# A change to a kernel

A Trainium2 kernel in raw Bass. Each change is traced through the code before it is run; then its result is given, and at the end why.

## The inputs

From the reference program:

~~~python
D_MODEL = 1024
BATCH = 1
SEQ = 512
DEPTH = 1
HEAD_DIM = 64
HEADS_PER_GROUP = D_MODEL // 2 // HEAD_DIM
ATTN_PATTERN = ((128, 1), (512, 4), (2048, 16))
N_ATTN_GROUPS = len(ATTN_PATTERN)
ATTN_WIDTH = HEADS_PER_GROUP * HEAD_DIM
QKV_GROUP_WIDTH = N_ATTN_GROUPS * ATTN_WIDTH
BLK = 128
SSM_WIDTH = D_MODEL // 2
SSM_GROUP = 16
SSM_GROUPS = SSM_WIDTH // SSM_GROUP
SSM_STATE = 64
DT_MIN = 1e-3
DT_MAX = 1e-1
D_FF = ((8 * D_MODEL + 3 * 256 - 1) // (3 * 256)) * 256
EPS = 1e-6
IN_COLS = 3 * QKV_GROUP_WIDTH + SSM_WIDTH + 2 * D_MODEL
SPLIT_POINTS = (QKV_GROUP_WIDTH, 2 * QKV_GROUP_WIDTH, 3 * QKV_GROUP_WIDTH,
                3 * QKV_GROUP_WIDTH + SSM_WIDTH, 3 * QKV_GROUP_WIDTH + SSM_WIDTH + D_MODEL)
kernel_name = "hybrid_gated_dilated_attn_s5_swiglu"
_drawn_inputs = setup_inputs
def setup_inputs(seed: int = 0) -> dict:
    key = jax.random.key(seed)
    ks = jax.random.split(key, 24)
    f32 = jnp.float32
    def normal(k, shape, scale):
        return jax.random.normal(k, shape, f32) * scale
    n_idx = jnp.arange(SSM_STATE, dtype=f32)
    return {
        "x": normal(ks[0], (BATCH, SEQ, D_MODEL), 1.0),
        "g_mix": 1.0 + normal(ks[1], (DEPTH, D_MODEL), 0.02),
        "w_in": normal(ks[2], (DEPTH, D_MODEL, IN_COLS), D_MODEL ** -0.5),
        "g_q": 1.0 + normal(ks[3], (DEPTH, HEAD_DIM), 0.02),
        "g_k": 1.0 + normal(ks[4], (DEPTH, HEAD_DIM), 0.02),
        "w_attn_proj": normal(ks[5], (DEPTH, ATTN_WIDTH, D_MODEL), ATTN_WIDTH ** -0.5),
        "lambda_re": -0.5 + normal(ks[6], (DEPTH, SSM_GROUPS, SSM_STATE), 0.01),
        "lambda_im": math.pi * n_idx + normal(ks[7], (DEPTH, SSM_GROUPS, SSM_STATE), 0.01),
        "log_dt": jax.random.uniform(ks[8], (DEPTH, SSM_GROUPS), f32, math.log(DT_MIN), math.log(DT_MAX)),
        "b_re": normal(ks[9], (DEPTH, SSM_GROUPS, SSM_STATE, SSM_GROUP), (2 * SSM_GROUP) ** -0.5),
        "b_im": normal(ks[10], (DEPTH, SSM_GROUPS, SSM_STATE, SSM_GROUP), (2 * SSM_GROUP) ** -0.5),
        "c_re": normal(ks[11], (DEPTH, SSM_GROUPS, SSM_GROUP, SSM_STATE), (2 * SSM_STATE) ** -0.5),
        "c_im": normal(ks[12], (DEPTH, SSM_GROUPS, SSM_GROUP, SSM_STATE), (2 * SSM_STATE) ** -0.5),
        "d_skip": normal(ks[13], (DEPTH, SSM_WIDTH), 1.0),
        "w_glu_a": normal(ks[14], (DEPTH, SSM_WIDTH, D_MODEL), SSM_WIDTH ** -0.5),
        "w_glu_b": normal(ks[15], (DEPTH, SSM_WIDTH, D_MODEL), SSM_WIDTH ** -0.5),
        "w_out": normal(ks[16], (DEPTH, D_MODEL, D_MODEL), D_MODEL ** -0.5),
        "g_ffn": 1.0 + normal(ks[17], (DEPTH, D_MODEL), 0.02),
        "w_ffn_gate": normal(ks[18], (DEPTH, D_MODEL, D_FF), D_MODEL ** -0.5),
        "w_ffn_up": normal(ks[19], (DEPTH, D_MODEL, D_FF), D_MODEL ** -0.5),
        "w_ffn_down": normal(ks[20], (DEPTH, D_FF, D_MODEL), D_FF ** -0.5),
    }
def setup_inputs(seed=0):
    import zlib
    import numpy as np
    out = dict(_drawn_inputs(seed))
    spreads = {}
    factors = {'g_mix': 8.0,
     'g_q': 8.0,
     'g_k': 8.0,
     'lambda_re': 64.0,
     'lambda_im': 39.088,
     'log_dt': 39.408,
     'b_re': 55.128,
     'b_im': 56.256,
     'c_re': 55.448,
     'c_im': 55.392,
     'g_ffn': 3.942}
    for name, (base, spread) in spreads.items():
        noise = np.random.default_rng([zlib.crc32(name.encode()), seed]).standard_normal(out[name].shape)
        drawn = base * np.exp(spread * noise) if base else spread * noise
        out[name] = __import__('jax').numpy.asarray(drawn.astype(out[name].dtype))
    for name, factor in factors.items():
        out[name] = (out[name] * factor).astype(out[name].dtype)
    return out
~~~

## The kernel

This version passes the check below. Parts that the changes do not touch are left out, as marked.

~~~python
from contextlib import ExitStack
import numpy as np
import concourse.bass as bass
from concourse import mybir
F32 = mybir.dt.float32
F32R = mybir.dt.float32r
ALU = mybir.AluOpType
ACT = mybir.ActivationFunctionType
AX_X = mybir.AxisListType.X
P = 128
SEQ = 512
DM = 1024
TB = SEQ // P
KT = DM // P
HD = 64
NPAIR = 4
AW = 512
FF = 2816
FT = FF // P
FB = FF // 256
EPS = 1e-6
NG = 32
NPR = NG // 2
CH = 16
CL = 8
NC = SEQ // CL
WRAW = 4
WSPL = 2
W_V0 = 0
W_U = W_V0 + 4
W_V1 = W_U + 4
W_QK = W_V1 + 4
W_V2 = W_QK + 24
W_GATE = W_V2 + 4
W_MIX = W_GATE + 16
W_OUT = W_MIX + 12
W_FFN = W_OUT + 8
W_DOWN = W_FFN + 4 * FB
W_END = W_DOWN + FT
TWO_PI = 6.283185307179586
# ... lines 41 to 43 left out
ROUND = 12582912.0
PI_BELOW = 3.1415925
NEG = -1.0e30
N_PARAMS = 3
PARAMS = 16 * N_PARAMS
SMALL = 3 + 2 * KT + CH + 4
def build(nc, t):
    with ExitStack() as ctx:
        sems = {}
        def sem(name):
            if name not in sems:
                sems[name] = ctx.enter_context(nc.semaphore(name))
            return sems[name]
        def sb(stack, name, shape, dt=F32):
            return stack.enter_context(nc.sbuf_tensor(name, shape, dt))
# ... lines 59 to 75 left out
        with nc.sbuf_tensor("early", [P, 34816], F32) as early:
            pass
        at = [0]
        def cut(arena, n, at=at):
            at[0] += n
            return arena[:, at[0] - n:at[0]]
        x_in_f = cut(early, TB * DM)
        zs = cut(early, 2 * TB * AW).rearrange("p (b m c) -> p b m c", b=2, m=TB)
        spare = cut(early, 2 * 2 * P)
        bc_f = cut(early, 4 * NPR * CH)
        ctr_f = bc_f[:, 0:2 * NPR * CH]
        bnat = bc_f[:, 2 * NPR * CH:4 * NPR * CH].rearrange("p (r q c) -> p r q c", r=2, q=NPR)
        bb_f = cut(early, 2 * (NPR + 1) * CH)
        m8row_f = cut(early, NPR * NC)
        aB_f = cut(early, 2 * NPR * CL * CH)
        ca = cut(early, 2 * NPR * (CL + 1) * CH).rearrange("p (r q k c) -> p r q k c", r=2, q=NPR, k=CL + 1)
        toep_f = cut(early, NG * CL * CH)
        rot_f = cut(early, 2 * NPR * NC)
        uc_f = cut(early, NG * NC)
        kall_f = cut(early, 1024)
        dadd = cut(early, 4 * CH).rearrange("p (g c) -> p g c", g=4)
# ... lines 97 to 103 left out
        xt = x_in_f.rearrange("p (k t) -> p k t", k=KT)
        sq = zs.rearrange("p b m c -> p (b m c)")
        uT = x_in_f[:, 0:4 * SEQ].rearrange("p (m x) -> p m x", m=4)
        w1T = x_in_f.rearrange("p (r q x) -> p r q x", r=2, q=NPR)
# ... lines 108 to 115 left out
        bb2 = toep_f[:, 2560:2560 + 2 * NPR * 2 * CH].rearrange("p (r q h c) -> p r q h c", r=2, q=NPR, h=2)
        xst = x_in_f.rearrange("p (r q h c) -> p r q h c", r=2, q=NPR, h=2)
        turned = [aB_f[:, n * 1024:(n + 1) * 1024] for n in range(4)]
        ygelu = rot_f
# ... lines 120 to 137 left out
        V_AT, V_STEP = 3072, 12544
        vt = [off(V_AT + b * V_STEP, 1536).rearrange("p (g n c) -> p g n c", g=3, n=TB) for b in range(2)]
        qT = off(4608, 1536).rearrange("p (g t) -> p g t", g=3)
        kT = off(6144, 1536).rearrange("p (g t) -> p g t", g=3)
        negs = off(7680, 1024).rearrange("p (b k) -> p b k", b=2)
        prob = off(8704, 1024).rearrange("p (b k) -> p b k", b=2)
        probT = off(9728, 2048).rearrange("p (b k) -> p b k", b=4)
        ost = [off(25344 + 32 * b, 32).rearrange("p (s n h e) -> p s n h e", s=2, n=TB, h=2) for b in range(2)]
        stats = off(25408, 128).rearrange("p (s n c) -> p s n c", s=2, n=TB)
        stats_nat = off(25536, 64).rearrange("p (n c) -> p n c", n=TB)
        yT_raw = off(11808, 2048).rearrange("p (m x) -> p m x", m=4)
        gate = off(17152, 8192).rearrange("p (m t) -> p m t", m=16)
        a_raw = off(0, 2048).rearrange("p (m t) -> p m t", m=4)
        a_tmp = off(2048, 2048).rearrange("p (m t) -> p m t", m=4)
        shares = off(4096, 4096).rearrange("p (i s t) -> p i s t", i=NPAIR, s=2)
        cmb = off(9728, 4 * 2 * 32).rearrange("p (x s n g) -> p x s n g", x=4, s=2, n=TB)
        shares_nat = off(9984, 64)
        shares_flat = off(10048, P)
        sgb = off(13856, 2048).rearrange("p (m t) -> p m t", m=4)
        x1 = off(0, 4096).rearrange("p (k t) -> p k t", k=KT)
        x1_sq = off(4096, 4096).rearrange("p (k t) -> p k t", k=KT)
        s_raw = off(8192, FT * SEQ).rearrange("p (m t) -> p m t", m=FT)
        sg = off(19456, 1024).rearrange("p (m t) -> p m t", m=2)
        y_out = off(4096, 4096).rearrange("p (k t) -> p k t", k=KT)
        ps = ctx.enter_context(nc.psum_tensor("ps", [P, 8, 512], F32))
        z_d = nc.dram_tensor("z_d", (9, SEQ, AW), F32, kind="Internal").ap()
        u_d = nc.dram_tensor("u_d", (NG * CH, CL, NC), F32, kind="Internal").ap()
        k_d = nc.dram_tensor("k_d", (NG, CH, CL * CH), F32, kind="Internal").ap()
        y_d = nc.dram_tensor("y_d", (NG * CH, CL, NC), F32, kind="Internal").ap()
        o_d = nc.dram_tensor("o_d", (SEQ, 4 * NPAIR), F32, kind="Internal").ap()
        w_d = nc.dram_tensor("w_d", (2, 2 * NPAIR, SEQ), F32, kind="Internal").ap()
        raw_landed = [sem(f"raw_landed{s}") for s in range(WRAW)]
        w_hi_done, w_lo_done = sem("w_hi_done"), sem("w_lo_done")
        gemm_steps = sem("gemm_steps")
        act_evac, dve_evac = sem("act_evac"), sem("dve_evac")
        misc_act, misc_dve = sem("misc_act"), sem("misc_dve")
        params_in = sem("params_in")
        xt_loaded = [sem(f"xt_loaded{n}") for n in range(TB)]
        gains_in, ident_in = sem("gains_in"), sem("ident_in")
        sq_done, sq_sum, norm_sums, norm_eps, norm_done = (
            sem("sq_done"), sem("sq_sum"), sem("norm_sums"), sem("norm_eps"), sem("norm_done"))
        norm_spread = sem("norm_spread")
        z_root, z_newton = sem("z_root"), sem("z_newton")
        zt_k_in, yT_in = sem("zt_k_in"), sem("yT_in")
        act_tab, dve_tab, pool_tab = sem("act_tab"), sem("dve_tab"), sem("pool_tab")
        hT_hi_done, hT_lo_done = sem("hT_hi_done"), sem("hT_lo_done")
        h2_hi_done, h2_lo_done, x1_squared, x1_added, x1_sums, norm2_eps, norm2_done, norm2_spread = (
            sem("h2_hi_done"), sem("h2_lo_done"), sem("x1_squared"), sem("x1_added"), sem("x1_sums"), sem("norm2_eps"),
            sem("norm2_done"), sem("norm2_spread"))
        ffn_evac, silu_done = sem("ffn_evac"), sem("silu_done")
        u_stored, uc_loaded = sem("u_stored"), sem("uc_loaded")
        z_stored, z_sq, z_sum, z_scaled, z_step = sem("z_stored"), sem("z_sq"), sem("z_sum"), sem("z_scaled"), sem("z_step")
        w1_filled, kall_done, kall_out = sem("w1_filled"), sem("kall_done"), sem("kall_out")
        k_stored, toep_in, xst_zeroed = sem("k_stored"), sem("toep_in"), sem("xst_zeroed")
        s_done, scan_step, xst_done, y_done = sem("s_done"), sem("scan_step"), sem("xst_done"), sem("y_done")
        y_stored, yT_hi_done, yT_lo_done = sem("y_stored"), sem("yT_hi_done"), sem("yT_lo_done")
        zt_qk_in, zt_v_in = sem("zt_qk_in"), sem("zt_v_in")
        qk_turned, scores_done, prob_done, prob_turned, o_done = (
            sem("qk_turned"), sem("scores_done"), sem("prob_done"), sem("prob_turned"), sem("o_done"))
        stats_done, stats_out, stats_in = sem("stats_done"), sem("stats_out"), sem("stats_in")
        cmb_dve, cmb_act, shares_done, shares_turned, shares_flat_done, shares_stored, spread_used, a_done, aT_hi_done, aT_lo_done = (
            sem("cmb_dve"), sem("cmb_act"), sem("shares_done"), sem("shares_turned"), sem("shares_flat_done"), sem("shares_stored"),
            sem("spread_used"), sem("a_done"),
            sem("aT_hi_done"), sem("aT_lo_done"))
        shares_spread = [sem(f"shares_spread{i}") for i in range(NPAIR)]
        glu_done, mix_mul, mix_done, mix_hi_done, mix_lo_done = (
            sem("glu_done"), sem("mix_mul"), sem("mix_done"), sem("mix_hi_done"), sem("mix_lo_done"))
        x1_in = sem("x1_in")
        s_raw_done, s_hi_done, s_lo_done = sem("mid_done"), sem("mid_hi_done"), sem("mid_lo_done")
        down_done, out_done, out_stored = sem("down_done"), sem("out_done"), sem("out_stored")
        MA_C, MA_W1, MA_K, MA_Y = 1, 5, 6, 10
        MD_W1, MD_S = 4, 5
        MA_PAIR, MD_PAIR = 11, 15
        MA_ATT, MD_ATT = MA_Y + NPAIR * MA_PAIR, MD_S + NPAIR * MD_PAIR
        def ma_probT(u):
            return 3 + u + 1
        def md_scores(u):
            return 3 + u + 1 + max(0, (u - 2) // 2)
        def md_out(n):
            return 3 + min(8, 2 * n + 4) + n + 1
        AE_U, DE_U = 0, 4
        AE_Z, DE_Z = AE_U + 18, DE_U + 18
        AE_G, DE_G = AE_Z + 16, DE_Z + 16
        AE_GLU, DE_GLU = AE_G + 8, DE_G + 8
        DE_MIX = DE_GLU + 8
        DE_OUT = DE_MIX + 8
        def wait_apart(eng, *waits):
            values = [eng.to_reg(value) for _, value in waits]
            eng.wait_ge(params_in, PARAMS)
            for (s, _), value in zip(waits, values):
                eng.wait_ge(s, value)
        def store_z(eng, sec, par):
            eng.dma_start(z_d[bass.ds(sec, 1)].rearrange("s (m p) c -> p (s m) c", p=P),
                          zs[:, bass.ds(par, 1)].rearrange("p b m c -> p (b m) c")).then_inc(z_stored, 16)
        TAB = {}
        ctx.enter_context(nc.allow_non_contiguous_dma(reason="small parameters"))
        block = ctx.enter_context(nc.Block())
        def in_cols(cc):
            return lambda j, h: t["w_in"][bass.ds((2 * j + h) * P, P), bass.ds(cc * 512, 512)]
        def cols(w, c):
            return lambda j, h: w[(2 * j + h) * P:(2 * j + h + 1) * P, c * 512:(c + 1) * 512]
        @block.sync
        def _(sp):
            def load(w, j, src, slot=None):
                if not (isinstance(w, int) and w < WRAW):
                    sp.wait_ge(w_lo_done, w - WRAW + 1)
                for h in range(2):
                    sp.dma_start(w_raw[:, j % WRAW, h * 512:(h + 1) * 512], src(j, h)).then_inc(raw_landed[j % WRAW], 16)
# ... lines 246 to 251 left out
            sp.dma_start(ident[:, :], t["ident"]).then_inc(ident_in, 16)
            pin(bc_f, t["bc"])
            pin(masks[:, :], t["masks"])
            for j in range(4):
                load(W_U + j, j, in_cols(9))
            sp.wait_ge(act_evac, AE_U + 2)
            sp.wait_ge(dve_evac, 2)
            store_z(sp, 6, 0)
            for j in range(4):
                load(W_V1 + j, j, in_cols(7))
            sp.wait_ge(dve_evac, DE_U + 2)
            sp.dma_start(u_d.rearrange("(m p) j c -> p m (j c)", p=P), uT).then_inc(u_stored, 16)
            load(W_QK, 0, in_cols(0))
            sp.wait_ge(u_stored, 16)
            ug = u_d.rearrange("(g h) j c -> h g j c", h=CH)
            for j in range(CL):
                sp.dma_start(uc[(CL - 1 - j) * CH:(CL - j) * CH], ug[:, :, j, :]).then_inc(uc_loaded, 16)
            for j in range(1, 4):
                load(W_QK + j, j, in_cols(0))
            sp.wait_ge(act_evac, AE_U + 4)
            sp.wait_ge(dve_evac, DE_U + 4)
            store_z(sp, 7, 1)
            with sp.Fori(1, 6) as c:
                for j in range(4):
                    load(W_QK + 4 * c + j, j, in_cols(c))
            for j in range(4):
                load(W_V2 + j, j, in_cols(8))
            for j in range(4):
                load(W_GATE + j, j, in_cols(10))
            def load_rows(sec, dst, i, done):
                src = z_d[sec][:, bass.ds(i * P, P)]
                if sec % 3 == 0:
                    sp.dma_start(dst.rearrange("p (n c) -> p n c", n=TB), src.rearrange("(n p) c -> p n c", p=P)
                                 ).then_inc(done, 16)
                else:
                    v = src.rearrange("(m a b) c -> a m b c", a=4, b=4)
                    for b in range(4):
                        sp.dma_start(dst[:, b * P:(b + 1) * P], v[:, :, b]).then_inc(done, 16)
            def load_pair(i, sections):
                for s in sections:
                    load_rows(s, off(s * 512, 512), i, zt_qk_in if s < 4 else zt_k_in)
            def load_values(i):
                for g in range(3):
                    load_rows(6 + g, late[:, bass.ds((i % 2) * V_STEP + (V_AT + g * 512), 512)], i, zt_v_in)
            sp.wait_ge(z_stored, 16 * 7)
            load_pair(0, range(4))
            sp.wait_ge(z_stored, 16 * 8)
            load_pair(0, (4, 5))
            sp.wait_ge(act_evac, AE_Z)
            sp.wait_ge(dve_evac, DE_Z)
            store_z(sp, 8, 0)
            sp.wait_ge(z_stored, 16 * 9)
            load_values(0)
            sp.wait_ge(y_stored, 16 * CL)
            with sp.Fori(1, NPAIR) as i:
                load(W_GATE + 4 * i, 0, in_cols(i + 10))
                sp.wait_ge(qk_turned, 6 * i)
                load_pair(i, range(6))
                load(W_GATE + 4 * i + 1, 1, in_cols(i + 10))
                sp.wait_ge(o_done, 4 * i - 3)
                load_values(i)
                for j in range(2, 4):
                    load(W_GATE + 4 * i + j, j, in_cols(i + 10))
            w = W_MIX
            for mat, c in (("b", 0), ("a", 0), ("b", 1), ("a", 1), ("p", 0), ("p", 1)):
                src = t[{"b": "w_glu_b", "a": "w_glu_a", "p": "w_attn_proj"}[mat]]
                for j in range(2):
                    sp.wait_ge(w_lo_done, w - WRAW + 1)
                    for h in range(2):
                        sp.dma_start(w_raw[:, w % WRAW, h * 512:(h + 1) * 512],
                                     cols(src, c)(j, h)).then_inc(raw_landed[w % WRAW], 16)
                    w += 1
            for c in range(2):
                for j in range(4):
                    load(W_OUT + 4 * c + j, j, cols(t["w_out"], c))
                if c == 0:
                    sp.wait_ge(aT_lo_done, 4)
                    sp.dma_start(x1, t["xt"]).then_inc(x1_in, 16)
            with sp.Fori(0, FB) as f:
                for j in range(4):
                    sp.wait_ge(w_lo_done, W_FFN - WRAW + 1 + j + 4 * f)
                    for h, name in enumerate(("w_ffn_gate", "w_ffn_up")):
                        sp.dma_start(w_raw[:, j, h * 512:(h + 1) * 512].rearrange("p (k c) -> p k c", k=2),
                                     t[name][2 * j * P:(2 * j + 2) * P, bass.ds(f * 256, 256)]
                                     .rearrange("(k p) c -> p k c", p=P)).then_inc(raw_landed[j], 16)
            def down(w, j, row):
                sp.wait_ge(w_lo_done, w - WRAW + 1)
                for h in range(2):
                    sp.dma_start(w_raw[:, j, h * 512:(h + 1) * 512],
                                 t["w_ffn_down"][bass.ds(row * P, P), h * 512:(h + 1) * 512]).then_inc(raw_landed[j], 16)
            with sp.Fori(0, FT // 4) as q:
                for j in range(4):
                    down(W_DOWN + j + 4 * q, j, q * 4 + j)
            for j in range(FT % 4):
                down(W_DOWN + FT // 4 * 4 + j, j, FT // 4 * 4 + j)
            for m in range(KT):
                sp.wait_ge(out_done, m + 1)
                sp.dma_start(t["out"][m * P:(m + 1) * P, :], y_out[:, m]).then_inc(out_stored, 16)
            sp.wait_ge(out_stored, 16 * KT)
        @block.gpsimd
        def _(pool):
            n_tab = [0]
            def tab(ins):
                n_tab[0] += 1
                ins.then_inc(pool_tab, 1)
                pool.wait_ge(pool_tab, n_tab[0])
            def tt(out, a, b, op):
                tab(pool.tensor_tensor(out, a, b, op))
            def cmul(out_r, out_i, ar, ai, br, bi, tmp):
                tt(out_r, ar, br, ALU.mult)
                tt(tmp, ai, bi, ALU.mult)
                tt(out_r, out_r, tmp, ALU.subtract)
                tt(out_i, ar, bi, ALU.mult)
                tt(tmp, ai, br, ALU.mult)
                tt(out_i, out_i, tmp, ALU.add)
# ... lines 367 to 424 left out
            n = 1
            while n < NC:
                by = lambda a: a.unsqueeze(2).to_broadcast([P, NPR, n])
                cmul(rot[:, 0, :, n:2 * n], rot[:, 1, :, n:2 * n], rot[:, 0, :, 0:n], rot[:, 1, :, 0:n],
# ... lines 429 to 432 left out
                n *= 2
            tab(pool.tensor_copy(m8row, sv[M8].unsqueeze(2).to_broadcast([P, NPR, NC])))
            tab(pool.memset(m8row[:, :, 0:1], 0.0))
            TAB["all"] = n_tab[0]
# ... lines 437 to 446 left out
            pool.wait_ge(s_done, 1)
            pool.memset(xst, 0.0).then_inc(xst_zeroed, 1)
            pool.wait_ge(misc_act, MA_Y)
            for i in range(CL):
# ... lines 451 to 463 left out
            for c in range(2):
                for m in range(4):
                    pool.wait_ge(dve_evac, DE_G + 4 * c + m + 1)
                    g = gate[:, 8 + 4 * c + m]
                    pool.tensor_tensor(g, g, sgb[:, m], ALU.mult).then_inc(glu_done, 1)
# ... lines 469 to 476 left out
        def rounder(act):
            def hi(w, j):
                act.wait_ge(raw_landed[j % WRAW], (w - j % WRAW) // WRAW * 32 + 32 if isinstance(w, int)
                            else 8 * (w - j % WRAW) + 32)
                if not (isinstance(w, int) and w < WSPL):
                    act.wait_ge(gemm_steps, 4 * w - 4)
                nc.scalar.activation(w_hi[:, j % WSPL], w_raw[:, j % WRAW], ACT.Copy).then_inc(w_hi_done, 1)
            return hi
        def subtracter(dve):
            def lo(w, j):
                dve.wait_ge(w_hi_done, w + 1)
                nc.vector.tensor_tensor(w_lo[:, j % WSPL], w_raw[:, j % WRAW], w_hi[:, j % WSPL].bitcast(F32),
                                        ALU.subtract).then_inc(w_lo_done, 1)
            return lo
        @block.scalar
        def _(act):
            hi = rounder(act)
            def evac(out, m, w_last, func=ACT.Copy):
                act.wait_ge(gemm_steps, 4 * w_last + m + 1)
                nc.scalar.activation(out, ps[:, m], func).then_inc(act_evac, 1)
            def evac_rows(out, m, w_last):
                act.wait_ge(gemm_steps, 4 * w_last + m + 1)
                nc.scalar.activation(out, ps[:, m], ACT.Copy, scale=norm_row[:, m:m + 1]).then_inc(act_evac, 1)
            def squares(half):
                nc.scalar.activation(sq[:, half * 2048:half * 2048 + 2048], x_in_f[:, half * 2048:half * 2048 + 2048],
                                     ACT.Square).then_inc(sq_done, 1)
# ... lines 503 to 523 left out
            act.wait_ge(norm_done, 1)
            for m in (0, 2):
                evac_rows(zs[:, 0, m], m, W_V0 + 3)
            for j in range(1, 5):
                hi(W_U + j, j)
            def z_squares(c):
                act.wait_ge(act_evac, AE_Z - 12 + 2 * c)
                act.wait_ge(dve_evac, DE_Z - 12 + 2 * c)
                if not isinstance(c, int) or c > 0:
                    wait_apart(act, (z_sum, c))
                zc = zs[:, bass.ds(c % 2, 1)].rearrange("p b m c -> p (b m c)")
                nc.scalar.activation(zsq[:, 0:2048], zc, ACT.Square).then_inc(z_sq, 1)
            def z_roots(c):
                wait_apart(act, (z_sum, c + 1))
                nc.scalar.activation(z_r, z_r, ACT.Sqrt).then_inc(z_root, 1)
            def z_leaves(c):
                wait_apart(act, (z_stored, 16 * c + 32), (z_scaled, c + 1))
                store_z(act, c, c % 2)
            def z_chunk(w0, c, first):
                hi(w0 + 4 * c + 1, 1)
                if not first:
                    z_squares(c - 1)
                hi(w0 + 4 * c + 2, 2)
                hi(w0 + 4 * c + 3, 3)
                if not first:
                    z_roots(c - 1)
                hi(w0 + 4 * c + 4, 4)
                if first:
                    act.wait_ge(z_stored, 16)
                else:
                    z_leaves(c - 1)
                for m in (0, 2):
                    evac_rows(zs[:, bass.ds(c % 2, 1), m].rearrange("p b c -> p (b c)"), m, w0 + 4 * c + 3)
            for j in range(1, 5):
                hi(W_V1 + j, j)
            for m in (0, 2):
                evac_rows(zs[:, 1, m], m, W_V1 + 3)
            z_chunk(W_QK, 0, True)
            z_chunk(W_QK, 1, False)
            act.wait_ge(uc_loaded, 16 * CL)
            for f in (0, 2, 4, 6):
                act.wait_ge(w1_filled, f + 1)
                nc.scalar.activation(w1T[:, f // 4, f % 4 * 4:f % 4 * 4 + 4].rearrange("p q x -> p (q x)"),
                                     ps[:, 4 + f % 4], ACT.Copy).then_inc(misc_act, 1)
            act.wait_ge(kall_done, 1)
            nc.scalar.activation(kall_f[:, 0:512], ps[:, 4], ACT.Copy).then_inc(misc_act, 1)
            with act.Fori(2, 7) as c:
                z_chunk(W_QK, c, False)
            by_group = ygelu.rearrange("p (q h c) -> p q h c", q=NPR, h=2)
            for b in range(4):
                act.wait_ge(y_done, 1 + max(0, b - 1))
                if b < 2:
                    nc.scalar.activation(by_group[:, 0:8, b], ps[:, 4 + b].rearrange("p (q c) -> p q c", q=8),
                                         ACT.Gelu_apprx_tanh).then_inc(misc_act, 1)
                else:
                    nc.scalar.activation(ygelu[:, b * 512:(b + 1) * 512], ps[:, 4 + b], ACT.Gelu_apprx_tanh
                                         ).then_inc(misc_act, 1)
            with act.Fori(0, NPAIR // 2) as i2:
                for b in range(2):
                    i = i2 * 2 + b
                    hi(W_GATE + 1 + 4 * i, 1)
                    for g in range(3):
                        act.wait_ge(qk_turned, 6 * i + g + 1)
                        nc.scalar.activation(qT[:, g], ps[:, 4 + g], ACT.Copy, scale=gqk[:, 2:3]).then_inc(misc_act, 1)
                    for u in range(9):
                        if u < 8:
                            act.wait_ge(misc_dve, MD_S + md_scores(u) + MD_PAIR * i)
                            n, h = u // 2, u % 2
                            if u >= 2:
                                act.wait_ge(prob_turned, 8 * i + u - 1)
                            k0 = 0 if n else P
                            nc.scalar.activation(prob[:, u % 2, k0:256], negs[:, u % 2, k0:256], ACT.Exp, scale=-1.0,
                                                 bias=ost[b][:, 0, n, h, 0:1],
                                                 accum_out=ost[b][:, 0, n, h, 1:2])
                            nc.scalar.activation(prob[:, u % 2, 256:512], negs[:, u % 2, 256:512], ACT.Exp, scale=-1.0,
                                                 bias=ost[b][:, 1, n, h, 0:1],
                                                 accum_out=ost[b][:, 1, n, h, 1:2]).then_inc(prob_done, 1)
                        if u == 5:
                            act.wait_ge(yT_in, 32)
                            nc.scalar.activation(yT_hi[:, bass.ds(i, 1)].rearrange("p m (c i) -> p (m c) i", i=CL),
                                                 yT_raw[:, bass.ds(i, 1)].rearrange("p m (i c) -> p (m c) i", i=CL),
                                                 ACT.Copy).then_inc(yT_hi_done, 1)
                        if u >= 1:
                            v = u - 1
                            k0 = 0 if v // 2 else P
                            act.wait_ge(prob_turned, 8 * i + v + 1)
                            if v >= 4:
                                act.wait_ge(o_done, 4 * i + v // 2 - 1)
                            nc.scalar.activation(probT[:, v % 4, k0:512], ps[:, 6, k0:512], ACT.Copy).then_inc(misc_act, 1)
                        if u in (1, 4, 7):
                            hi(W_GATE + u // 3 + 2 + 4 * i, u // 3 + 2)
                    for m in range(4):
                        g = gate[:, bass.ds(i * 4 + m, 1)].rearrange("p b c -> p (b c)")
                        act.wait_ge(dve_evac, DE_Z + m + 1 + 4 * i)
                        nc.scalar.activation(g, g, ACT.Sigmoid).then_inc(act_evac, 1)
            w = W_MIX
            hi(w + 1, w + 1)
# ... lines 621 to 655 left out
            def second_row(k):
                act.wait_ge(dve_evac, DE_MIX + k + 1)
                nc.scalar.activation(h2_hi[:, k], x1[:, k], ACT.Copy, scale=gffnT[:, k:k + 1]).then_inc(h2_hi_done, 1)
                nc.scalar.activation(x1_sq[:, k], x1[:, k], ACT.Square).then_inc(x1_squared, 1)
# ... lines 660 to 670 left out
            def silus(f, first=1):
                for j in range(first, 5):
                    hi(W_FFN + j + 4 * f, j)
                for m in range(2):
                    act.wait_ge(ffn_evac, 4 * f + m + 1)
                    nc.scalar.activation(sg[:, m], sg[:, m], ACT.Silu).then_inc(silu_done, 1)
            def mid_hi(row, j, q):
                act.wait_ge(gemm_steps, 4 * (W_DOWN + j - 1) + 4 * q if isinstance(q, int) else 4 * (W_DOWN + j - 1) + 4 * q)
                nc.scalar.activation(hT_hi[:, j % 2], s_raw[:, bass.ds(row, 1)].rearrange("p b c -> p (b c)"),
                                     ACT.Copy).then_inc(s_hi_done, 1)
# ... lines 681 to 694 left out
        def _(dve):
            lo = subtracter(dve)
            V = nc.vector
            n_tab = [0]
            def tab(ins):
                n_tab[0] += 1
                ins.then_inc(dve_tab, 1)
                dve.wait_ge(dve_tab, n_tab[0])
            def evac_rows(out, m, w_last):
                dve.wait_ge(gemm_steps, 4 * w_last + m + 1)
                V.tensor_scalar(out, ps[:, m], norm_row[:, m:m + 1], None, ALU.mult).then_inc(dve_evac, 1)
            dve.wait_ge(gains_in, 16)
            for j in range(4):
# ... lines 708 to 737 left out
            for m in (1, 3):
                evac_rows(zs[:, 0, m], m, W_V0 + 3)
            dve.wait_ge(norm_spread, 1)
            V.tensor_copy(norm_all[:, :], ps[:, 7]).then_inc(norm_eps, 1)
# ... lines 742 to 744 left out
            for m in range(4):
# ... lines 746 to 748 left out
                V.tensor_tensor(uT[:, m].rearrange("p (j c) -> p j c", j=CL),
                                ps[:, 4 + m].rearrange("p (c j) -> p j c", j=CL),
                                norm_all[:, :].rearrange("p (c j) -> p j c", j=CL), ALU.mult).then_inc(dve_evac, 1)
            for j in range(2, 5):
                lo(W_V1 + j, j)
            for m in (1, 3):
                evac_rows(zs[:, 1, m], m, W_V1 + 3)
            def z_sums(c):
                dve.wait_ge(z_sq, c + 1)
                V.tensor_reduce(z_ss, zsq[:, 0:2048].rearrange("p (g e) -> p g e", e=HD), AX_X, ALU.add).then_inc(z_step, 1)
                dve.wait_ge(z_step, 2 * c + 1)
                V.tensor_scalar(z_ss, z_ss, 1.0 / HD, EPS, ALU.mult, ALU.add).then_inc(z_step, 1)
                dve.wait_ge(z_step, 2 * c + 2)
                V.reciprocal(z_r, z_ss).then_inc(z_sum, 1)
            def z_scale(c):
                zh = zs[:, bass.ds(c % 2, 1)].rearrange("p b m (g e) -> p (b m g) e", e=HD)
                wait_apart(dve, (z_root, c + 1))
                V.tensor_tensor(z_t, z_r, z_r, ALU.mult).then_inc(z_newton, 1)
                dve.wait_ge(z_newton, 4 * c + 1)
                V.tensor_tensor(z_t, z_t, z_ss, ALU.mult).then_inc(z_newton, 1)
                dve.wait_ge(z_newton, 4 * c + 2)
                V.tensor_scalar(z_t, z_t, -0.5, 1.5, ALU.mult, ALU.add).then_inc(z_newton, 1)
                dve.wait_ge(z_newton, 4 * c + 3)
                V.tensor_tensor(z_r, z_r, z_t, ALU.mult).then_inc(z_newton, 1)
                dve.wait_ge(z_newton, 4 * c + 4)
                V.tensor_tensor(zh, zh, z_r.unsqueeze(2).to_broadcast([P, 32, HD]), ALU.mult).then_inc(z_scaled, 1)
            def z_chunk(c, first=False, also=()):
                lo(W_QK + 4 * c + 1, 1)
                for step in also[0:1]:
                    step()
                lo(W_QK + 4 * c + 2, 2)
                if not first:
                    z_sums(c - 1)
                lo(W_QK + 4 * c + 3, 3)
                for step in also[2:3]:
                    step()
                if not first:
                    z_scale(c - 1)
                lo(W_QK + 4 * c + 4, 4)
                for step in also[1:2]:
                    step()
                dve.wait_ge(z_stored, 16 * c + 16)
                for m in (1, 3):
                    evac_rows(zs[:, bass.ds(c % 2, 1), m].rearrange("p b c -> p (b c)"), m, W_QK + 4 * c + 3)
            z_chunk(0, True)
            z_chunk(1)
# ... lines 795 to 806 left out
            def scan(ins, sync=True):
                n_scan[0] += 1
                ins.then_inc(scan_step, 1)
                if sync:
                    dve.wait_ge(scan_step, n_scan[0])
# ... lines 812 to 816 left out
            grid = lambda a: a.rearrange("p (q c) -> p q c", q=NPR)
            cut_c = lambda a: grid(a)[:, :, 0:NC - 1]
            def to_states(r, half_step, op):
                for h in range(2):
                    rows = slice(64 * h, 64 * h + 64)
                    ins = V.tensor_tensor(xst[rows, r, :, h, 1:NC], cut_c(turned[r])[rows], cut_c(tmp)[rows], op)
                    if r == 0 or h == 0:
                        half_step(ins)
                    else:
                        ins.then_inc(xst_done, 1)
            def turn_re():
                dve.wait_ge(s_done, 1)
                dve.wait_ge(pool_tab, TAB["all"])
                dve.wait_ge(k_stored, 64)
                scan(V.tensor_tensor(zr, s_re, r_re, ALU.mult), False)
                scan(V.tensor_tensor(tmp, s_im, r_im, ALU.mult))
                scan(V.tensor_tensor(zr, zr, tmp, ALU.add))
            def turn_im():
                scan(V.tensor_tensor(zi, s_im, r_re, ALU.mult), False)
                V.tensor_tensor(tmp, s_re, r_im, ALU.mult).then_inc(misc_dve, 1)
                dve.wait_ge(misc_dve, MD_S)
                dve.wait_ge(scan_step, n_scan[0])
                scan(V.tensor_tensor(zi, zi, tmp, ALU.subtract))
            def scan_re():
                scan(V.tensor_tensor_scan(yr, m8row_f, zr, 0.0, ALU.mult, ALU.add))
            def scan_im():
                scan(V.tensor_tensor_scan(yi, m8row_f, zi, 0.0, ALU.mult, ALU.add))
            def back_re():
                dve.wait_ge(xst_zeroed, 1)
                scan(V.tensor_tensor(cut_c(zr), cut_c(yr), cut_c(r_re), ALU.mult), False)
                scan(V.tensor_tensor(cut_c(tmp), cut_c(yi), cut_c(r_im), ALU.mult))
                to_states(0, scan, ALU.subtract)
            def back_im():
                scan(V.tensor_tensor(cut_c(zi), cut_c(yi), cut_c(r_re), ALU.mult), False)
                scan(V.tensor_tensor(cut_c(tmp), cut_c(yr), cut_c(r_im), ALU.mult))
                to_states(1, scan, ALU.add)
# ... lines 853 to 855 left out
            def add_o(i, n):
                V.tensor_copy(o_sum[:, bass.ds(2 * i, 1), n * P:(n + 1) * P].rearrange("p b t -> p (b t)"), ps[:, 7, 0:P])
                V.tensor_copy(o_sum[:, bass.ds(2 * i + 1, 1)].rearrange("p o (x y b) -> p (o b) y x", y=4, b=4)[:, n],
                              ps[:, 7, P:2 * P].rearrange("p (y x) -> p y x", y=4)).then_inc(misc_dve, 1)
            with dve.Fori(0, NPAIR // 2) as i2:
                for b in range(2):
# ... lines 862 to 892 left out
                    for m in range(4):
                        dve.wait_ge(gemm_steps, 4 * (W_GATE + 3) + m + 1 + 16 * i)
                        V.tensor_tensor(gate[:, bass.ds(i * 4 + m, 1)].rearrange("p b c -> p (b c)"), ps[:, m],
                                        norm_all[:, :], ALU.mult).then_inc(dve_evac, 1)
            n_cmb = [0]
            def step(ins, sync=True):
                n_cmb[0] += 1
                ins.then_inc(cmb_dve, 1)
                if sync:
                    dve.wait_ge(cmb_dve, n_cmb[0])
# ... lines 903 to 916 left out
            def combined(i):
                dve.wait_ge(shares_spread[i], 32)
                V.tensor_tensor(a_raw[:, i], o_sum[:, 2 * i], shares[:, i, 0], ALU.mult)
                V.tensor_tensor(a_tmp[:, i], o_sum[:, 2 * i + 1], shares[:, i, 1], ALU.mult).then_inc(spread_used, 1)
                dve.wait_ge(spread_used, i + 1)
                V.tensor_tensor(a_raw[:, i], a_raw[:, i], a_tmp[:, i], ALU.add).then_inc(a_done, 1)
            def gated(c, w):
                for m in range(4):
                    dve.wait_ge(gemm_steps, 4 * (w + 3) + m + 1)
                    dve.wait_ge(act_evac, AE_G + 4 * c + m + 1)
                    V.tensor_tensor(sgb[:, m], sgb[:, m], ps[:, m], ALU.mult).then_inc(dve_evac, 1)
            w = W_MIX
            for j in range(1, 4):
# ... lines 930 to 948 left out
            for c in range(2):
                lo(w + 1, w + 1)
                lo(w + 2, w + 2)
                for m in range(4):
                    dve.wait_ge(gemm_steps, 4 * (w + 1) + m + 1)
                    ga = gate[:, 4 * c + m]
                    V.tensor_tensor(ga, ga, ps[:, m], ALU.mult).then_inc(dve_evac, 1)
                    dve.wait_ge(dve_evac, DE_GLU + 4 * c + m + 1)
                    dve.wait_ge(glu_done, 4 * c + m + 1)
                    V.tensor_tensor(ga, ga, gate[:, 8 + 4 * c + m], ALU.add).then_inc(mix_done, 1)
# ... lines 959 to 963 left out
            def second_lo(k):
                dve.wait_ge(h2_hi_done, k + 1)
                V.scalar_tensor_tensor(out=h2_lo[:, k], in0=x1[:, k], scalar=gffnT[:, k:k + 1], in1=h2_hi[:, k].bitcast(F32),
                                       op0=ALU.mult, op1=ALU.subtract).then_inc(h2_lo_done, 1)
            def residual(c):
                for m in range(4):
                    dve.wait_ge(gemm_steps, 4 * (W_OUT + 4 * c + 3) + m + 1)
                    V.tensor_tensor(x1[:, 4 * c + m], x1[:, 4 * c + m], ps[:, 4 * c + m], ALU.add).then_inc(dve_evac, 1)
            for j in range(1, 5):
                lo(W_OUT + j, j)
# ... lines 974 to 986 left out
            def swiglu(f):
                for m in range(4):
                    dve.wait_ge(gemm_steps, 4 * (W_FFN + 3) + m + 1 + 16 * f)
                    out = sg[:, m] if m < 2 else s_raw[:, bass.ds(f * 2 + m - 2, 1)].rearrange("p b c -> p (b c)")
                    V.tensor_tensor(out, ps[:, m], norm_all[:, :], ALU.mult).then_inc(ffn_evac, 1)
                for m in range(2):
                    dve.wait_ge(silu_done, 2 * f + m + 1)
                    dve.wait_ge(ffn_evac, 4 * f + m + 3)
                    s_at = s_raw[:, bass.ds(f * 2 + m, 1)].rearrange("p b c -> p (b c)")
                    V.tensor_tensor(s_at, s_at, sg[:, m], ALU.mult).then_inc(s_raw_done, 1)
# ... lines 997 to 1006 left out
            def columns_done(f):
                for j in range(1, 5):
                    lo(W_FFN + j + 4 * f, j)
                swiglu(f)
            def mid_lo(row, j):
                dve.wait_ge(s_hi_done, row + 1)
                V.tensor_tensor(hT_lo[:, j % 2], s_raw[:, bass.ds(row, 1)].rearrange("p b c -> p (b c)"),
                                hT_hi[:, j % 2].bitcast(F32), ALU.subtract).then_inc(s_lo_done, 1)
# ... lines 1015 to 1029 left out
        def _(pe):
            T = nc.tensor
# ... lines 1032 to 1046 left out
            def by_token(acts, j):
                return lambda m, h, w, a: (acts[a][:, 2 * j + h, m * P:(m + 1) * P], w)
            def by_feature(acts, j):
                return lambda m, h, w, a: (w[:, m * P:(m + 1) * P], acts[a][:, 2 * j + h, :])
            def columns(w0, n, how, acts, bank_free, ready=None, bank0=0):
                for j in range(n):
                    jj = j if not isinstance(w0, int) else w0 + j
                    yield from products(w0 + j, jj, j == 0, j == n - 1, how(acts, j), bank_free,
                                        ready and (lambda m, j=j: ready(j, m)), bank0)
            def split_rows(done, base):
                def ready(j, m):
                    if m == 0:
                        pe.wait_ge(done, base + 2 * j + 2)
                return ready
            def run(gen):
                for _ in gen:
                    pass
            h_acts, y_acts, a_acts = (hT_hi, hT_lo), (yT_hi, yT_lo), (aT_hi, aT_lo)
            def gained_rows(j, m):
                if m == 0:
                    pe.wait_ge(hT_lo_done, 2 * j + 2)
# ... lines 1068 to 1081 left out
            def sums_read(m):
                if m >= 2:
                    pe.wait_ge(norm_eps, m - 1)
            run(columns(W_U, 4, by_feature, h_acts, sums_read, None, 4))
            def alternating(a0, d0):
                def free(m):
                    pe.wait_ge(act_evac if m % 2 == 0 else dve_evac, (a0 if m % 2 == 0 else d0) + m // 2 + 1)
                return free
            run(columns(W_V1, 4, by_token, h_acts, alternating(0, 0)))
            with pe.Fori(0, 2) as c:
                run(columns(W_QK + 4 * c, 4, by_token, h_acts, alternating(AE_U + 2 + 2 * c, DE_U + 2 + 2 * c)))
            pe.wait_ge(pool_tab, TAB["ca"])
            pe.wait_ge(misc_act, MA_C)
            pe.wait_ge(dve_evac, DE_U + 2)
            for f in range(8):
                if f >= 4:
                    pe.wait_ge(misc_act if f % 2 == 0 else misc_dve, (MA_C if f % 2 == 0 else 0) + (f - 4) // 2 + 1)
                for x in range(4):
                    ins = T.transpose(ps[:, 4 + f % 4, x * P:(x + 1) * P],
                                      aB[:, f // 4, f % 4 * 4 + x].rearrange("p k c -> p (k c)"), ident[:, :])
                ins.then_inc(w1_filled, 1)
            pe.wait_ge(misc_act, MA_C + 3)
            for q in range(NPR):
                for r in range(2):
                    ins = T.matmul(ps[32 * (q % 4):32 * (q % 4) + 32, 4, q // 4 * P:(q // 4 + 1) * P],
                                   bb2[:, r, q].rearrange("p h c -> p (h c)"),
                                   ca[:, r, q, 0:CL].rearrange("p k c -> p (k c)"), start=r == 0, stop=r == 1)
            ins.then_inc(kall_done, 1)
            with pe.Fori(2, 4) as c:
                run(columns(W_QK + 4 * c, 4, by_token, h_acts, alternating(AE_U + 2 + 2 * c, DE_U + 2 + 2 * c)))
            pe.wait_ge(uc_loaded, 16 * CL)
            pe.wait_ge(misc_act, MA_K)
            pe.wait_ge(misc_dve, MD_W1)
            for r in range(2):
                for q in range(NPR):
                    for h in range(2):
                        ins = T.matmul(ps[64 * h:64 * h + 64, 4 + 2 * r + q // 8, q % 8 * NC:(q % 8 + 1) * NC],
                                       w1T[:, r, q, 64 * h:64 * h + 64], uc[:, 2 * q + h], start=True, stop=True)
            ins.then_inc(s_done, 1)
            with pe.Fori(4, 7) as c:
                run(columns(W_QK + 4 * c, 4, by_token, h_acts, alternating(AE_U + 2 + 2 * c, DE_U + 2 + 2 * c)))
            pe.wait_ge(xst_done, 1)
            pe.wait_ge(toep_in, 16 * CL)
            def y_at(q, h):
                return (4 + h, q * NC) if q < 8 else (4 + q // 4, (q % 4 * 2 + h) * NC)
            def from_kernel(q):
                for h in range(2):
                    bank, at = y_at(q, h)
                    for c in range(2):
                        ins = T.matmul(ps[64 * c:64 * c + 64, bank, at:at + NC], toep[:, 2 * q + h, 64 * c:64 * c + 64],
                                       uc[:, 2 * q + h], start=False, stop=True, skip_group_check=True)
                return ins
            def out_rows(r, q):
                return ca[:, r, q, 1:CL + 1].rearrange("p k c -> p (k c)")
            for q in range(8):
                for r in range(2):
                    for c in range(2):
                        for h in range(2):
                            T.matmul(ps[64 * c:64 * c + 64, 4 + h, q * NC:(q + 1) * NC],
                                     out_rows(r, q)[64 * h:64 * h + 64, 64 * c:64 * c + 64],
                                     xst[64 * h:64 * h + 64, r, q, h], start=r == 0, stop=r == 1)
            for q in range(8):
                ins = from_kernel(q)
            ins.then_inc(y_done, 1)
            for b in (2, 3):
                for q in range(4 * b, 4 * b + 4):
                    at = q % 4 * 2 * NC
                    for r in range(2):
                        T.matmul(ps[:, 4 + b, at:at + 2 * NC], out_rows(r, q), xst[:, r, q].rearrange("p h c -> p (h c)"),
                                 start=r == 0, stop=r == 1)
                for q in range(4 * b, 4 * b + 4):
                    ins = from_kernel(q)
                ins.then_inc(y_done, 1)
            def scores(i, n):
                heads = (slice(0, 64), slice(64, 128))
                k0 = 0 if n else P
                q = slice(n * P, (n + 1) * P)
                for h in range(2):
                    if n:
                        pe.wait_ge(misc_dve, MD_S + md_scores(2 * n - 2 + h) + MD_PAIR * i)
                    T.matmul(ps[:, 4 + h, k0:256], qT[heads[h], 0, q], kT[heads[h], 0, n * P - P + k0:n * P + P],
                             start=True, stop=True)
                for g in (1, 2):
                    for h in range(2):
                        ins = T.matmul(ps[:, 4 + h, (g + 1) * P:(g + 2) * P], qT[heads[h], g, q], kT[heads[h], g, q],
                                       start=True, stop=True)
                        if g == 2:
                            ins.then_inc(scores_done, 1)
            def turn_prob(i, u):
                pe.wait_ge(prob_done, 8 * i + u + 1)
                if u:
                    pe.wait_ge(misc_act, MA_Y + ma_probT(u - 1) + MA_PAIR * i)
                for x in range(0 if u // 2 else 1, 4):
                    ins = T.transpose(ps[:, 6, x * P:(x + 1) * P], prob[:, u % 2, x * P:(x + 1) * P], ident[:, :])
                ins.then_inc(prob_turned, 1)
            def values(i, n, b):
                pe.wait_ge(misc_act, MA_Y + ma_probT(2 * n + 1) + MA_PAIR * i)
                if n == 0:
                    pe.wait_ge(zt_v_in, 16 * 9 * i + 16 * 9)
                else:
                    pe.wait_ge(misc_dve, MD_S + md_out(n - 1) + MD_PAIR * i)
                terms = ([(0, 0, n - 1)] if n else []) + [(0, 1, n), (1, 2, n), (1, 3, n)]
                for s, blk, key in terms:
                    g = (0, 0, 1, 2)[blk]
                    for h in range(2):
                        ins = T.matmul(ps[h * HD:(h + 1) * HD, 7, s * P:(s + 1) * P], vt[b][:, g, key, h * HD:(h + 1) * HD],
                                       probT[:, (2 * n + h) % 4, blk * P:(blk + 1) * P],
                                       start=blk in ((0 if n else 1), 2), stop=blk in (1, 3))
                ins.then_inc(o_done, 1)
            pe.wait_ge(act_evac, AE_Z)
            pe.wait_ge(dve_evac, DE_Z)
            with pe.Fori(0, NPAIR // 2) as i2:
                for b in range(2):
                    i = i2 * 2 + b
                    pe.wait_ge(zt_qk_in, 16 * 10 * i + 16 * 10)
                    pe.wait_ge(misc_dve, MD_S + md_scores(7) - MD_PAIR + MD_PAIR * i)
                    def gate_bank_free(m):
                        pe.wait_ge(dve_evac, DE_Z - 3 + m + 4 * i)
                    gates = columns(W_GATE + 4 * i, 4, by_feature, h_acts, gate_bank_free)
                    for s in range(6):
                        if s < 3:
# ... lines 1203 to 1226 left out
            def by_act(a0):
                return lambda m: pe.wait_ge(act_evac, a0 + m + 1)
            def by_dve(d0):
                return lambda m: pe.wait_ge(dve_evac, d0 + m + 1)
            pe.wait_ge(yT_lo_done, 4)
            w = W_MIX
# ... lines 1233 to 1248 left out
            def ffn(f, j):
                w = W_FFN + j + 4 * f
                pe.wait_ge(w_lo_done, w + 1)
                for m in range(4):
                    if j == 0:
                        if isinstance(f, int):
                            pe.wait_ge(dve_evac, DE_MIX + m + 1)
                        else:
                            pe.wait_ge(ffn_evac, 4 * f - 3 + m)
# ... lines 1258 to 1268 left out
            pe.wait_ge(x1_added, KT - 1)
            pe.wait_ge(dve_evac, DE_OUT)
            for n in range(TB):
                ins = T.matmul(ps[:, 4, 2 * n:2 * n + 2], x1_sq[:, 0, n * P:(n + 1) * P], ones[:, 0:2], start=True, stop=True)
# ... lines 1273 to 1301 left out
def constants():
    q = np.arange(P)[:, None]
    k = np.arange(P)[None, :]
    tq, tk = 4 * (q % 32) + q // 32, 4 * (k % 32) + k // 32
    allowed = [k >= q, k <= q, tk <= tq, (q // 32 == k // 32) & (k <= q)]
    masks = np.concatenate([np.where(a, 0.0, NEG) for a in allowed], axis=1).astype(np.float32)
    return {"masks": masks, "ident": np.eye(P, dtype=np.float32)}
def parameters(p):
# ... lines 1310 to 1314 left out
    eye16 = np.tile(np.eye(CH, dtype=np.float32), (P // CH, 1))
    gains = [np.tile(p[name].reshape(HD, 1), (2, 1)) for name in ("g_q", "g_k")]
# ... lines 1317 to 1321 left out
def kernel(**inputs):
# ... lines 1323 to 1328 left out
    for name, a in {**large, **parameters(inputs), **constants()}.items():
# ... lines 1330 to 1333 left out
        dram[name] = nc.dram_tensor("in_" + name, a.shape, mybir.dt.from_np(a.dtype), kind="ExternalInput").ap()
    dram["out"] = nc.dram_tensor("out_0", (DM, SEQ), F32, kind="ExternalOutput").ap()
# ... lines 1336 to 1339 left out
~~~

## The check

Each version is built for the chip and then run in the instruction-level simulator with its race detector on. The run must end, and the outputs must be finite and agree with the reference within bounds. A version can fail by a data race, a semaphore race, a deadlock, NaN or inf, wrong values, a read of memory that it has not written, or a refusal by the build. The simulator fills memory that was never written with NaN and refuses most reads of bytes that still belong to an earlier tile.

## Change 1, to the kernel above

~~~diff
--- before.py
+++ after.py
@@ -297,9 +297,6 @@
             load_pair(0, range(4))
             sp.wait_ge(z_stored, 16 * 8)
             load_pair(0, (4, 5))
-            sp.wait_ge(act_evac, AE_Z)
-            sp.wait_ge(dve_evac, DE_Z)
-            store_z(sp, 8, 0)
             sp.wait_ge(z_stored, 16 * 9)
             load_values(0)
             sp.wait_ge(y_stored, 16 * CL)
@@ -569,6 +566,9 @@
             nc.scalar.activation(kall_f[:, 0:512], ps[:, 4], ACT.Copy).then_inc(misc_act, 1)
             with act.Fori(2, 7) as c:
                 z_chunk(W_QK, c, False)
+            act.wait_ge(act_evac, AE_Z)
+            act.wait_ge(dve_evac, DE_Z)
+            store_z(act, 8, 0)
             by_group = ygelu.rearrange("p (q h c) -> p q h c", q=NPR, h=2)
             for b in range(4):
                 act.wait_ge(y_done, 1 + max(0, b - 1))
@@ -1133,25 +1133,23 @@
                 return ins
             def out_rows(r, q):
                 return ca[:, r, q, 1:CL + 1].rearrange("p k c -> p (k c)")
-            for q in range(8):
-                for r in range(2):
-                    for c in range(2):
-                        for h in range(2):
-                            T.matmul(ps[64 * c:64 * c + 64, 4 + h, q * NC:(q + 1) * NC],
-                                     out_rows(r, q)[64 * h:64 * h + 64, 64 * c:64 * c + 64],
-                                     xst[64 * h:64 * h + 64, r, q, h], start=r == 0, stop=r == 1)
-            for q in range(8):
-                ins = from_kernel(q)
-            ins.then_inc(y_done, 1)
             for b in (2, 3):
+                for q in range(4 * b - 8, 4 * b - 4):
+                    for r in range(2):
+                        for c in range(2):
+                            for h in range(2):
+                                T.matmul(ps[64 * c:64 * c + 64, 4 + h, q * NC:(q + 1) * NC],
+                                         out_rows(r, q)[64 * h:64 * h + 64, 64 * c:64 * c + 64],
+                                         xst[64 * h:64 * h + 64, r, q, h], start=r == 0, stop=r == 1)
                 for q in range(4 * b, 4 * b + 4):
                     at = q % 4 * 2 * NC
                     for r in range(2):
                         T.matmul(ps[:, 4 + b, at:at + 2 * NC], out_rows(r, q), xst[:, r, q].rearrange("p h c -> p (h c)"),
                                  start=r == 0, stop=r == 1)
-                for q in range(4 * b, 4 * b + 4):
-                    ins = from_kernel(q)
-                ins.then_inc(y_done, 1)
+            for q in range(NPR):
+                ins = from_kernel(q)
+                if q in (7, 11, 15):
+                    ins.then_inc(y_done, 1)
             def scores(i, n):
                 heads = (slice(0, 64), slice(64, 128))
                 k0 = 0 if n else P
~~~

### Trace

1. The diff, hunk by hunk.
 - Sync queue: `wait_ge(act_evac, AE_Z)`, `wait_ge(dve_evac, DE_Z)` and `store_z(sp, 8, 0)` go. It touches `zs[:, 0]`, `z_d[8]` and `z_stored`.
 - Scalar queue: the same two waits and `store_z(act, 8, 0)` come after `Fori(2, 7)`, before the gelu loop.
 - PE: the state-term matmuls for q 0..7 (banks 4, 5) are split into q 0..3 and q 4..7 and interleaved with q 8..11 (bank 6) and q 12..15 (bank 7). All `from_kernel` calls move to the end. `y_done` is raised at q 7, 11 and 15.

2. Counts for the moved waits. ScalarE adds to `act_evac` 2 (V0), 2 (V1) and 2 for each of seven chunks, so 18 = `AE_Z`. VectorE adds 2 + 4 + 2 + 14 = 22 = `DE_Z`. Chunk c = 6 writes `zs[:, 0]`, because 6 % 2 = 0, and `store_z(act, 8, 0)` reads parity 0. Both engines' rows are covered: m 0, 2 by `act_evac` and m 1, 3 by `dve_evac`.

3. Can ScalarE now block something that VectorE needs to reach 22? VectorE's chunk 6 evacuation waits for `z_stored` 16*6+16 = 112 and for `gemm_steps`. The value 112 is seven stores: sections 6, 7 and 0..4. Section 4 leaves in ScalarE's chunk 5, already issued. PE runs chunk 6 before `xst_done`, so that wait cannot hold it back. The root that VectorE's `z_scale(5)` needs is issued in ScalarE's chunk 6, ahead of the new wait. The hidden interleaved VectorE steps include the scan steps. The printed ones wait for `s_done`, `k_stored`, `pool_tab` and `xst_zeroed`. The ScalarE work behind these is `misc_act` up to 6, before the loop, and chunk roundings and evacuations inside the loop, all ahead of the new wait. No cycle appears.

4. The shared semaphore. `z_leaves(c)` waits for 16c+32 and then issues one store. At c = 0 it waits for 32, at c = 3 for 80, at c = 5 for 112. Section 5's store carries the count from 112 to 128. After it ScalarE issues two evacuations and now section 8's store. Does anything wait for 128 first? Neither moved wait does. Before the change, sync passed `z_stored` 128 before issuing section 8. Now both DMAs can be in flight, and sync's `sp.wait_ge(z_stored, 16 * 8)` guards the read of `z_d[5]`.

5. Is that wait ambiguous? The Trainium skill's "DMA: Bandwidth & Descriptors" warns that two DMAs in flight on one semaphore can fill each other's count, and that a queue's completions are not FIFO in general. It also says each engine's increment is a strongly ordered write that lands after every earlier write from that engine. Both stores have the same shape, 128 partitions outermost, so each spreads over all 16 engines of the one ScalarE queue. A count of 128 could still mix engines on silicon: one engine may have posted twice and another not at all. The remaining question is what the check's model does with two DMAs of one queue.

6. The existing kernel gives evidence. `store_z(sp, 6, 0)` and `store_z(sp, 7, 1)` share a queue and `z_stored`. The second is issued after `act_evac` 4 and `dve_evac` 8, which the V0, U and V1 evacuations supply. ScalarE and VectorE wait for `z_stored` 16 only after their V1 evacuations. No printed line makes section 7's store wait for section 6's: the intermediate sync waits name `u_stored`, `w_lo_done` and evacuation counts. So sections 6 and 7 can be in flight together while 16 is awaited to free `zs[:, 0]`, and that version passes with the detector on. Same-queue increments are therefore apparently taken in order. The new pair, 5 then 8, is on one queue too; the old pair was on two queues and had the 128 wait. The suspicion is answered for the check by this evidence rather than by a chip guarantee, so it keeps some weight.

7. The removed sync waits. Sync still waits for `z_stored` 144 before `load_values(0)`. All nine stores are needed for 144, and section 8's store follows the evacuation waits on ScalarE. The evacuation and scan ordering reaches sync through that DMA. The loads between, `load_pair(0, range(4))` at 112 and `(4, 5)` at 128, preceded the removed waits before the change as well and lost nothing. Sections 0..4 are all stored by 112.

8. Who overwrites `zs[:, 0]` while section 8's store reads it? ScalarE writes only `ygelu`, cut from `rot_f`, next. `load_values(0)` waits for 144. The mapping of `off` is left out, so other late tiles cannot be placed exactly. Their waits are unchanged, and the new store stands in program order before all of ScalarE's attention work.

9. PSUM written-bits. "PSUM" in the Trainium skill says a starting matmul clears bits for the whole bank in its quadrants, so order within each bank matters. Banks 4 and 5, old: state terms q 0, 1, ..., 7, then kernel terms q 0..7. New: q 0..3, then (after bank 6 work) q 4..7, then kernel terms 0..7. The sequence is identical. Bank 6: state q 8..11, then kernel 8..11, identical. Bank 7: 12..15, then kernel 12..15, identical. For q = 5 each r = 0 start is followed by r = 1 in that bank and half with no other start between. Every accumulate therefore meets the bits it met before, and the sums receive the same terms in the same order.

10. Are banks 6 and 7 free when bank 6 is written earlier? Their last content was `s_im`, read by VectorE in `turn_re` and `turn_im` before `to_states(1, ...)` raises `xst_done`, which PE waits for. `toep_in` is also waited for at the top. The h = 0 row tile writes bank 4 and h = 1 writes bank 5, so two row tiles never share a bank.

11. `y_done` values. PE raises 1 after q = 7 (banks 4 and 5 complete), 2 after q = 11 (bank 6), 3 after q = 15 (bank 7). ScalarE waits for 1, 1, 2, 3 for b = 0..3. While it reads banks 4 and 5, PE's remaining kernel terms write only banks 6 and 7: `y_at(8, h)` gives bank 6, `y_at(15, h)` bank 7. When ScalarE reads bank 6, PE's remaining kernel terms are on bank 7. Matmuls complete in program order by the skill, so each increment on the last matmul covers its bank. Each value now implies more finished work than before, hence no reader of `y_done` is weakened.

12. Weighing. The PE reordering preserves every per-bank sequence and its handshakes are sound. The riskiest access is sync's read of `z_d[5]` after `wait_ge(z_stored, 16 * 8)`, with section 8's store possibly in flight. Both stores come from the one ScalarE queue, and the section 6 and 7 pair shows such overlap accepted. The forecast is a pass, with a semaphore race as the main alternative.

Verdict before the run: it passes the check (chance of passing: 73 in 100).

### Result

The version failed with a semaphore race.

~~~text
SemaphoreRace: SP (I-219) waits for semaphore $145 z_stored >= 128, which can be met by Activation (I-1350) (incremented it to 128) and also by Activation (I-1379) (incremented it to 144): on hardware the wait may pass after either.
~~~

## Trying a fix

Step 4 found it: SP's `sp.wait_ge(z_stored, 16 * 8)` wants section 5's increment to 128 (I-1350), but section 8's store (I-1379, to 144) may be in flight. ScalarE must wait for 128 before `store_z(act, 8, 0)`, replacing the order that SP's queue gave.

~~~diff
--- before.py
+++ after.py
@@ -569,4 +569,5 @@
             act.wait_ge(act_evac, AE_Z)
             act.wait_ge(dve_evac, DE_Z)
+            act.wait_ge(z_stored, 16 * 8)
             store_z(act, 8, 0)
             by_group = ygelu.rearrange("p (q h c) -> p q h c", q=NPR, h=2)
~~~

With the wait, section 8's increment follows all eight increments that SP's 128 counts, so it cannot stand in for any. Sections 6, 7 and 0 to 5 give exactly 128 and all are issued before the wait, so no deadlock appears. SP's 144 still needs all nine stores. The remaining risk is a second fault hidden behind this one, in the PE reordering or where left-out lines relied on SP's removed evacuation waits; it looks small. Chance of passing: 88 in 100.

The patched version passed the check.

The run confirms that `act.wait_ge(z_stored, 16 * 8)` removes the race and shows no second fault; the patched version was not run on a chip. The patch cures the fault. It gives up the overlap of section 8's store with section 5's, and holds ScalarE's gelu loop behind the eighth store. The move and the PE reordering stay. The wait could equally stand before the two evacuation waits.

## Why change 1 failed

Among equal increments, such as these stores', one that a wait does not count must come after that wait or after every increment it counts. The Trainium skill's "DMA: Bandwidth & Descriptors" gives the reason: a later DMA's early engine increments can fill the earlier one's count. Before the change SP's own program order supplied this. On a chip `load_pair(0, (4, 5))` could read `z_d[5]` before all of it landed, though no hardware run shows it.

The trace in hindsight. Steps 4 and 5 reached the exact pair and the skill's rule, then step 6 dropped it: "Same-queue increments are therefore apparently taken in order." That was inferred from sections 6 and 7, and the run contradicts it: sections 5 and 8 share ScalarE's queue and were refused. Step 6 also misread that pair when it said that no printed line makes section 7's store wait for section 6's. Between the two stores SP issues the store to `u_d` and waits with `sp.wait_ge(u_stored, 16)`. All three DMAs have 128 partitions outermost and so use all 16 engines. By the strongly ordered increments of step 5, each engine's `u_stored` increment lands after its increment for section 6. Section 7's increments therefore come after all 16 of section 6's. Nothing of the kind stood between the stores of sections 5 and 8.

The better comparison was `z_leaves`, where `(z_stored, 16 * c + 32)` makes each store wait for the previous total. Section 5 waits for 112; the new store waited for no such total. Step 7's "lost nothing" is also false: the read of sections 4 and 5 lost the program order on SP that kept section 8 behind its wait. Step 12's forecast rested on both errors. A smaller slip is in step 11: not each value of `y_done` implies more finished work than before, since 3 implies the same work; that no reader is weakened still holds. The PE reordering was judged sound, and the patched version passes with it.

To carry over. When a DMA that increments a shared semaphore moves to another queue, check each wait on a lower total: the new place must still hold the DMA back until that wait has passed or until the increments that it counts are complete, or the DMA needs its own semaphore.
